# A change to a kernel

A Trainium2 kernel in raw Bass. Each change is traced through the code before it is run; then its result is given, and at the end why.

## The inputs

From the reference program:

~~~python
D_MODEL = 1024
BATCH = 1
SEQ = 256
DEPTH = 2
N_MIXERS = 2
N_SSM_LAYERS = (DEPTH + 1) // 2
N_ATT_LAYERS = DEPTH // 2
SSM_WIDTH = D_MODEL // 2
SSM_CH = 16
SSM_GROUPS = SSM_WIDTH // SSM_CH
SSM_STATE = 64
DT_MIN, DT_MAX = 1e-3, 1e-1
HEAD_DIM = 64
N_HEADS = D_MODEL // HEAD_DIM
N_KV_HEADS = N_HEADS // 4
KV_GROUP = N_HEADS // N_KV_HEADS
IDX_HEADS = max(4, D_MODEL // 128)
IDX_DIM = 64
TOPK_MAX = 256
Q_BLOCK = 128
ROPE_THETA = 10000.0
ATT_SPLITS = (N_HEADS * HEAD_DIM, N_KV_HEADS * HEAD_DIM, N_KV_HEADS * HEAD_DIM,
              IDX_HEADS * IDX_DIM, IDX_DIM, IDX_HEADS)
ATT_IN_COLS = sum(ATT_SPLITS)
D_FF = 4 * D_MODEL
NORM_EPS = 1e-6
DEPTH_2 = 1
SSD_EXPAND = 2
D_INNER = SSD_EXPAND * D_MODEL
SSD_HEAD_DIM = 64
SSD_HEADS = D_INNER // SSD_HEAD_DIM
SSD_GROUPS = 8
D_STATE = 128
SSD_CONV = 4
SSD_CHUNK = 128
SSD_CONV_DIM = D_INNER + 2 * SSD_GROUPS * D_STATE
SSD_NORM_GROUP = D_INNER // SSD_GROUPS
ATTN_WINDOWS = (128, 512, 2048)
ATTN_BLOCK = 128
def setup_inputs(seed=0):
    out = dict(first_inputs(seed))
    for name, value in second_inputs(seed + 1).items():
        if name != "x":
            out[name + "_2"] = value
    return out
def setup_inputs(seed=0):
    import zlib
    import numpy as np
    out = dict(_drawn_inputs(seed))
    spreads = {}
    factors = {'ssm_lam_re': 49.958,
     'norm1_g_2': 2.832,
     'ssd_conv_b_2': 8.0,
     'd_skip_2': 21.654,
     'ssd_norm_g_2': 4.318,
     'q_norm_g_2': 8.0,
     'k_norm_g_2': 8.0,
     'norm2_g_2': 3.214,
     'ffn_conv_b_2': 8.0}
    for name, (base, spread) in spreads.items():
        noise = np.random.default_rng([zlib.crc32(name.encode()), seed]).standard_normal(out[name].shape)
        drawn = base * np.exp(spread * noise) if base else spread * noise
        out[name] = __import__('jax').numpy.asarray(drawn.astype(out[name].dtype))
    for name, factor in factors.items():
        out[name] = (out[name] * factor).astype(out[name].dtype)
    return out
~~~

## The kernel

This version passes the check below. Parts that the changes do not touch are left out, as marked.

~~~python
import concourse.bass as bass
from concourse import mybir
from contextlib import ExitStack
import numpy as np
F32 = mybir.dt.float32
F32R = mybir.dt.float32r
BF16 = mybir.dt.bfloat16
I32 = mybir.dt.int32
ALU = mybir.AluOpType
ACT = mybir.ActivationFunctionType
AXIS = mybir.AxisListType
P = 128
SEQ = 256
TB = SEQ // P
D = 1024
KD = D // P
# ... lines 17 to 24 left out
NH, NKV, HD, IH, TOPK = 16, 4, 64, 8, 64
QW, KW, IW = NH * HD, NKV * HD, IH * HD
VOFF, QIOFF = QW + KW, QW + 2 * KW
KIOFF = QIOFF + IW
WIOFF = KIOFF + HD
ATT_COLS = WIOFF + IH
ATT_TAIL = ATT_COLS - 4 * 512
DIN, SG, SH, DSTATE = 2048, 8, 32, 128
# ... lines 33 to 42 left out
C_ID, C_UU, C_GT, C_NEGT, C_CAUS, C_DIL, C_COS, C_SIN, C_SEL, C_PAR = (
# ... lines 44 to 48 left out
JOBS1 = [(0, h0, 4) for h0 in (0, 1, 8, 9)] + [(1, h0, 2) for h0 in (0, 1, 4, 5, 8, 9, 12, 13)]
IJOBS = [(0, h0, 4) for h0 in (0, 1)] + [(1, h0, 2) for h0 in (0, 1, 4, 5)]
# ... lines 51 to 53 left out
P_ATT, P_B2, P_SSD, P_WOUT2 = 37, 82, 111, 143
# ... lines 55 to 68 left out
class Steps:
    def __init__(self, eng, sem):
        self.eng, self.sem, self.n, self.off = eng, sem, 0, 0
    def link(self, ins):
        ins.then_inc(self.sem, 1)
        self.n += 1
        self.eng.wait_ge(self.sem, self.off + self.n)
# ... lines 76 to 81 left out
def build(nc, ins, out):
    ctx = ExitStack()
    with ctx:
        def sb(name, shape, dt=F32):
            return ctx.enter_context(nc.sbuf_tensor(name, shape, dt))
        sems = {}
        def S(name):
            if name not in sems:
                sems[name] = ctx.enter_context(nc.semaphore(name))
            return sems[name]
# ... lines 92 to 94 left out
        XH = sb("XH", [P, KD, SEQ], F32R)
        XL = sb("XL", [P, KD, SEQ], F32R)
# ... lines 97 to 110 left out
        half = sb("half", [P, 24])
# ... lines 112 to 120 left out
        acc = ctx.enter_context(nc.psum_tensor("acc", [P, TB, D], F32))
        wk = ctx.enter_context(nc.psum_tensor("wk", [P, 4, 512], F32))
        accf = acc[:, :, :].rearrange("p a n -> p (a n)")
        def carve(at, *shape):
            n = int(np.prod(shape))
            v = arena[:, at:at + n]
            if len(shape) == 2:
                return v.rearrange("p (a b) -> p a b", a=shape[0])
            if len(shape) == 3:
                return v.rearrange("p (a b c) -> p a b c", a=shape[0], b=shape[1])
            return v
        ident = cst[:, C_ID:C_ID + P]
        cosT = cst[:, C_COS:C_COS + 128].rearrange("p (b d) -> p b d", b=TB)
        sinT = cst[:, C_SIN:C_SIN + 128].rearrange("p (b d) -> p b d", b=TB)
# ... lines 135 to 161 left out
        alog = sb("alog", [P, SH])
        dtb = sb("dtb", [P, SH])
        relu_b = carve(0, 2, 512)
        sq_b = carve(1024, 2, 512)
        pj = carve(0, TB, ATT_COLS)
        qT1 = carve(4240, 8, SEQ)
# ... lines 168 to 176 stand in the diff
        keep = carve(10640, TB, SEQ)
        p1 = carve(11152, 3, 512)
        pT1 = carve(12688, 2, 512)
        qk2 = carve(0, TB, AW)
        v2 = carve(3072, TB, AW)
        qT2 = carve(6144, 12, SEQ)
# ... lines 183 to 187 left out
        dt_tok = carve(14336, TB, SH)
        a_tok = carve(14400, TB, SH)
        sp1 = carve(14464, TB, SH)
        sp2 = carve(14528, TB, SH)
        sp3 = carve(14592, TB, SH)
# ... lines 193 to 222 left out
        wi_s = sb("wi_s", [P, TB, IH])
# ... lines 224 to 229 left out
        aw_in, aw_out = kview(ins["att_w_in"][0]), kview(ins["att_w_out"][0])
# ... lines 231 to 233 left out
        def _(sp):
            ring = Ring()
            def load(a, b, shape):
                first = ring.n < 2
                s, _, piece = ring.next()
                rows_k, n = shape
                for part, src in zip("ab", (a, b)):
                    if not first:
                        sp.wait_ge(S(f"lo_{part}"), piece - 1)
                    dst = raw[:, s % 2, "ab".index(part), 0:rows_k * n]
                    sp.dma_start(dst.rearrange("p (k n) -> p k n", n=n), src).then_inc(S(f"loaded_{part}{s % 2}"), 16)
            def up(w, c0):
                cs = bass.ds(c0, 256)
                load(w[:, 0:4, cs], w[:, 4:8, cs], (4, 256))
            def chunk4(w, c0):
                for kk in (0, 4):
                    cs = bass.ds(c0, 512)
                    load(w[:, kk:kk + 2, cs], w[:, kk + 2:kk + 4, cs], (2, 512))
            def down(w, k0):
                load(w[:, bass.ds(k0, 1), :], w[:, bass.ds(k0 + 1, 1), :], (1, 1024))
            def narrow(w, c0, n):
                load(w[:, 0:4, c0:c0 + n], w[:, 4:8, c0:c0 + n], (4, n))
# ... lines 256 to 260 left out
            def mlp(layer):
# ... lines 262 to 264 left out
                    up(w1[layer], i * 512 + 256)
                    down(w2[layer], i * 4)
                    up(w1[layer], i * 512 + 512)
                    down(w2[layer], i * 4 + 2)
                ring.leave((MC - 2) // 2)
                up(w1[layer], (MC - 1) * 256)
# ... lines 271 to 279 stand in the diff
            narrow(w_in2, DTOFF, SH)
            for off in (Q2OFF, V2OFF, K2OFF):
                for c in range(3):
                    chunk4(w_in2, off + 512 * c)
            for c in range(8):
                up(w_in2, GATEOFF + 256 * c)
# ... lines 286 to 302 left out
            for k in range(0, KD, 2):
# ... lines 304 to 313 left out
                gate_val(i * 2 + 2)
                down1(i * 2 + 1)
            ring.leave((FC - 2) // 2)
            gate_val(FC - 1)
            down1(FC - 2)
            down1(FC - 1)
# ... lines 320 to 326 stand in the diff
                return 1024 if (m in (42, 43) or (m % 2 == 0 and 2 <= m < 42)) else 2048
            return SMALL.get(n, 2048)
        def low_part(eng, tensor_tensor, ring, part, n):
            s, _, piece = ring.next()
            m = n // 2
            cs = slice(0, m) if part == "a" else slice(m, n)
# ... lines 333 to 338 stand in the diff
            link(eng.tensor_copy(e[:, :, 1, 1:2], sm5[:, 4, i0:i1].unsqueeze(2)))
            L = 1
            while L < SEQ:
                n = min(L, SEQ - 1 - L)
                er, ei = e[:, :, 0, 1:1 + n], e[:, :, 1, 1:1 + n]
                ur = e[:, :, 0, L:L + 1].to_broadcast([P, i1 - i0, n])
                ui = e[:, :, 1, L:L + 1].to_broadcast([P, i1 - i0, n])
                nr, ni = e[:, :, 0, L + 1:L + 1 + n], e[:, :, 1, L + 1:L + 1 + n]
                tmp = etmp[:, at:at + (i1 - i0) * n].rearrange("p (i t) -> p i t", i=i1 - i0)
                eng.tensor_tensor(nr, er, ur, ALU.mult)
                eng.tensor_tensor(ni, er, ui, ALU.mult)
                link(eng.tensor_tensor(tmp, ei, ui, ALU.mult))
                link(eng.tensor_tensor(nr, nr, tmp, ALU.subtract))
                link(eng.tensor_tensor(tmp, ei, ur, ALU.mult))
                link(eng.tensor_tensor(ni, ni, tmp, ALU.add))
                L *= 2
        @block.gpsimd
        def _(pool):
            ring = Ring()
            steps = Steps(pool, S("pool_step"))
            G = nc.gpsimd
            nc.gpsimd.memset(ones[:, :], 1.0).then_inc(S("ones_set"), 1)
            steps.link(G.memset(half[:, :], -0.5))
            def row_rstd(e):
                for tb in range(TB):
                    cs = slice(tb, tb + 1)
                    pool.wait_ge(S("ssq_ready"), TB * e + tb + 1)
                    steps.link(G.tensor_scalar(nv[:, cs], ssq[:, cs], 1.0 / D, EPS, ALU.mult, ALU.add))
                    G.tensor_tensor(rstd[:, cs], nv[:, cs], half[:, cs], ALU.pow).then_inc(S("rstd_ready"), 1)
            def upto(n):
                while ring.n <= n:
                    low_part(pool, nc.gpsimd.tensor_tensor, ring, "b", size(ring.n))
# ... lines 371 to 377 left out
            upto(1)
            pool.wait_ge(S("sin5_ready"), 1)
            turn_table(G, steps.link, E_SPLIT, ST, 1536)
            upto(3)
            for i in range(ST):
                b = i % 2
                pool.wait_ge(S("bu_read"), i + 1)
                G.tensor_tensor(rotB[:, b, 0, :], rotB[:, b, 1, :], rotB[:, b, 0, :], ALU.subtract)\
# ... lines 386 to 389 left out
                G.tensor_tensor(prod_im[:, b, 0, :], zz[:, b, 0, :], e_tab[:, i, 1, :], ALU.mult)
                G.tensor_tensor(prod_im[:, b, 1, :], zz[:, b, 1, :], e_tab[:, i, 0, :], ALU.mult)\
                    .then_inc(S("xi5_ready"), 1)
            upto(6)
            row_rstd(1)
            row_rstd(2)
            upto(8)
            upto(5)
            loop(7, 1, 9)
# ... lines 399 to 404 stand in the diff
            upto(P_ATT + 16)
            loop(7, 1, P_ATT + 17)
            upto(P_B2 + 1)
            row_rstd(7)
            row_rstd(8)
            upto(P_SSD + 5)
            with pool.Fori(0, 3) as i:
                ring.enter(i, 2)
                steps.enter(i, 0)
                for j in range(8):
                    low_part(pool, G.tensor_tensor, ring, "b", 2048)
            ring.leave(3)
            upto(P_WOUT2 + 5)
            row_rstd(9)
            upto(P_WOUT2 + 8)
            loop(9, 1, P_WOUT2 + 9)
            upto(P_WOUT2 + 4 + 43)
        @block.tensor
        def _(pe):
            ring = Ring()
            mm = nc.tensor.matmul
            def arrived():
                s, _, piece = ring.next()
                pe.wait_ge(S("lo_a"), piece + 1)
                pe.wait_ge(S("lo_b"), piece + 1)
                return s
            def used(ins):
                ins.then_inc(S("piece_done"), 1)
            def three(o, lh, ll, rh, rl, start, stop, skip=False):
                mm(o, lh, rh, start=start, stop=False, skip_group_check=skip)
                mm(o, lh, rl, start=False, stop=False, skip_group_check=skip)
                return mm(o, ll, rh, start=False, stop=stop, skip_group_check=skip)
            def ch_major(s, bank, paired=False):
                for j in range(2):
                    for k in range(KD):
                        w = (j * KD + k) * P if paired else k * 256 + j * P
                        last = three(wk[:, bank, j * SEQ:(j + 1) * SEQ], HI[:, s, w:w + P], LO[:, s, w:w + P],
                                     XH[:, k, :], XL[:, k, :], k == 0, k == KD - 1)
                return last
            def tok_major(s, outs, k0, kt, n, start, stop, xh=XH, xl=XL, skip=False):
                for tb in range(TB):
                    for k in range(kt):
                        ts = slice(tb * P, (tb + 1) * P)
                        last = three(outs(tb), xh[:, k0 + k, ts], xl[:, k0 + k, ts], HI[:, s, k * n:(k + 1) * n],
                                     LO[:, s, k * n:(k + 1) * n], start and k == 0, stop and k == kt - 1, skip)
                return last
            def clear_acc():
                for q in range(4):
                    mm(accf[:, q * 512:(q + 1) * 512], zero_bf[:, 0:P], zero_bf[:, :], start=True, stop=False,
                       skip_group_check=True)
            def down(s, tiles, last_group, kt=2):
                for tb in range(TB):
                    ts = slice(tb * P, (tb + 1) * P)
# ... lines 458 to 522 left out
            for i in range(ST):
# ... lines 524 to 528 left out
                for n, (c, x) in enumerate(((ct5[:, 0, q, js], prod_re[:, b, 0, :]), (ct5n[:, q, js], prod_re[:, b, 1, :]),
                                            (ct5[:, 1, q, js], prod_im[:, b, 0, :]), (ct5[:, 1, q, js], prod_im[:, b, 1, :]))):
                    last = mm(accf[js, q * 512:q * 512 + SEQ], c, x, start=(n == 0), stop=(n == 3))
# ... lines 532 to 535 left out
            s = arrived()
# ... lines 537 to 544 left out
            used(last)
            pe.wait_ge(S("z2_lo"), 2)
            clear_acc()
            for p in range(2):
                s = arrived()
                used(down(s, lambda kk: (XH[:, 4 + 2 * p + kk, :], XL[:, 4 + 2 * p + kk, :]), p == 1))
            def mlp(layer):
# ... lines 552 to 554 left out
                def mlp_up(c, par):
                    if not (isinstance(c, int) and c + base < 2):
                        pe.wait_ge(S("hid_read"), c + base - 1)
                    s = arrived()
                    used(ch_major(s, par))
                def mlp_down(c, par, end=False):
                    pe.wait_ge(S("hid_lo"), c + base + 1)
                    s = arrived()
                    used(down(s, lambda kk: (HH[:, par, kk, :], HL[:, par, kk, :]), end))
# ... lines 564 to 572 left out
                    ring.enter(i, 1)
                    turn(i * 2 + 2)
                ring.leave(MC // 2 - 2)
                mlp_up(MC - 1, 1)
                mlp_down(MC - 2, 0)
                mlp_down(MC - 1, 1, True)
# ... lines 579 to 632 stand in the diff
                for b in range(4):
# ... lines 634 to 639 stand in the diff
                for b in range(nh):
                    hd = h0 + 2 * b
                    o = 1024 + (n % 2) * 512 + b * P
                    for kb in range(tb + 1):
                        last = mm(accf[64 * (hd % 2):64 * (hd % 2) + 64, o:o + P],
                                  pj[:, kb, VOFF + (hd // 4) * 64:VOFF + (hd // 4) * 64 + 64],
# ... lines 646 to 657 stand in the diff
                s = arrived()
                used(down(s, lambda kk: (XH[:, 2 * p + kk, :], XL[:, 2 * p + kk, :]), p == 3))
            mlp(1)
            norm_transpose(4)
            xT_wait(4)
            s = arrived()
            used(tok_major(s, lambda tb: wk[:, tb, 0:SH], 0, KD, SH, True, True))
            def qk_transpose(c):
                j = c % 6 if c < 3 else c - 3
                pe.wait_ge(S("qk2_normed"), j + 1)
                for tb in range(TB):
# ... lines 669 to 671 left out
                    for b in range(4):
                        col = (c % 3) * 512 + b * P
                        last = nc.tensor.transpose(accf[:, (n % 2) * 512 + b * P:(n % 2) * 512 + (b + 1) * P],
                                                   qk2[:, tb, col:col + P], ident)
                    last.then_inc(S("qkT2_psum"), 1)
            for c in range(9):
# ... lines 678 to 683 left out
                for part in range(2):
                    s = arrived()
                    last = tok_major(s, lambda tb: wk[:, 2 * (c % 2) + tb, :], 4 * part, 4, 512, part == 0, part == 1)
                    used(last)
# ... lines 688 to 691 left out
            for n, (lhs, b) in enumerate(((UU, 0), (UU, 1), (GT, 0))):
                last = mm(accf[:, 1024 + n * 32:1024 + (n + 1) * 32], lhs, a_tok[:, b, :], start=True, stop=True)
            last.then_inc(S("cs_psum"), 1)
            gate_slot = [0]
            def gate_half(c, tb):
                if tb == 0:
                    if c >= 1:
                        pe.wait_ge(S("gate_read"), c)
                    gate_slot[0] = arrived()
                s = gate_slot[0]
                for k in range(KD):
                    ts = slice(tb * P, (tb + 1) * P)
                    last = three(accf[:, 1536 + tb * 256:1536 + (tb + 1) * 256], XH[:, k, ts], XL[:, k, ts],
                                 HI[:, s, k * 256:(k + 1) * 256], LO[:, s, k * 256:(k + 1) * 256], k == 0, k == KD - 1)
# ... lines 706 to 711 left out
            def scores2(n):
                hd, tb = JOBS2[n]
                K = P * (tb + 1)
                if n >= 2:
                    pe.wait_ge(S("s2_read"), n - 1)
                hs = slice(64 * (hd % 2), 64 * (hd % 2) + 64)
# ... lines 718 to 722 left out
            def transposed2(n):
                hd, tb = JOBS2[n]
# ... lines 725 to 730 left out
            def weighted2(n):
                hd, tb = JOBS2[n]
# ... lines 733 to 891 left out
        def _(act):
            ring = Ring()
            steps = Steps(act, S("act_step"))
# ... lines 895 to 904 left out
            with nc.allow_non_contiguous_dma(reason="two vectors of 32"):
                for dst, src in s5_loads(ins, rows, pair, braw, craw):
                    nc.scalar.dma_start(dst, src).then_inc(S("s5_in"), 16)
                nc.scalar.dma_start(cst[:, P:], ins["consts"][:, P:]).then_inc(S("consts_in"), 16)
                for dst, src in late_loads(ins, rows, alog, dtb):
                    nc.scalar.dma_start(dst, src).then_inc(S("late_in"), 16)
# ... lines 911 to 914 left out
            def hi_next():
# ... lines 916 to 919 left out
                for j, part in enumerate("ab"):
                    act.wait_ge(S(f"loaded_{part}{s % 2}"), k * 32 + (16 * (s // 2) + 16))
                    A(HI[:, s, j * m:(j + 1) * m], raw[:, s % 2, j, 0:m], ACT.Copy).then_inc(S(f"hi_{part}"), 1)
            def hi_to(n):
                while ring.n <= n:
                    hi_next()
            def done(n):
                act.wait_ge(S("piece_done"), n + 1)
# ... lines 928 to 936 left out
            def xT_high(n):
                for q in range(4):
                    tb, b = q // 2, q % 2
                    act.wait_ge(S("xT_psum"), 4 * n + q + 1)
                    A(XH[:, 4 * b:4 * b + 4, tb * P:(tb + 1) * P], wk[:, q, :].rearrange("p (k t) -> p k t", k=4),
                      ACT.Copy).then_inc(S("xT_hi"), 1)
# ... lines 943 to 952 left out
            A(pairb[:, :], accf[:, P:P + 32], ACT.Copy).then_inc(S("cols_ready"), 1)
# ... lines 954 to 980 left out
            hi_to(5)
            for q in range(4):
                act.wait_ge(S("yv_ready"), q + 1)
                steps.link(A(zf[:, q, :], yv[:, q, :], ACT.Gelu_apprx_tanh))
                A(XH[:, q, :], zf[:, q, :], ACT.Copy).then_inc(S("z_hi"), 1)
            act.wait_ge(S("glu_psum"), 1)
            for b in range(2):
                if b == 1:
                    done(2)
                A(gt5[:, 2 * b:2 * b + 2, :], wk[:, b, :].rearrange("p (j t) -> p j t", j=2), ACT.Tanh, scale=0.5)\
                    .then_inc(S("gt5_ready"), 1)
            for b in range(2):
                act.wait_ge(S("z2_ready"), b + 1)
                A(XH[:, 4 + 2 * b:6 + 2 * b, :], z2f[:, 2 * b:2 * b + 2, :], ACT.Copy, scale=0.5)\
                    .then_inc(S("z2_hi"), 1)
            hi_to(6)
            post(1, 4)
            def mlp(layer, first):
# ... lines 999 to 1001 left out
                def hidden(c, par, piece):
                    done(piece)
                    if not (isinstance(c, int) and c + base < 2):
                        act.wait_ge(S("hid_lo"), c + base - 1)
                    A(relu_b[:, par, :], wk[:, par, :], ACT.Relu).then_inc(S("hid_read"), 1)
# ... lines 1007 to 1009 left out
                hi_to(first + 3)
# ... lines 1011 to 1020 left out
                    ring.enter(i, 1)
                    turn(i * 2 + 2, i * 4 + (first + 5))
                ring.leave(MC // 2 - 2)
                hi_to(first + 2 * MC)
                hidden(MC - 1, 1, first + 2 * MC - 3)
                hi_to(first + 2 * MC + 1)
                post(2 + 2 * layer, first + 2 * MC - 1)
# ... lines 1028 to 1058 stand in the diff
                act.wait_ge(S("m1_ready"), n + 1)
                for b in range(nh):
                    s = p1[:, n % 3, b * K:(b + 1) * K]
                    last = A(s, s, ACT.Exp, bias=small[:, n % 2, 1, b:b + 1], scale=HD ** -0.5,
# ... lines 1063 to 1083 stand in the diff
            pre(3)
            xT_high(4)
            def qk_evac(c):
                gcol = pcol(2, R_QG if c < 3 else R_KG)
                dst, t = (qT2 if c < 3 else kT2), c % 3
                for tb in range(TB):
                    n = TB * (c if c < 3 else c - 3) + tb
                    act.wait_ge(S("qkT2_psum"), n + 1)
                    A(dst[:, 4 * t:4 * t + 4, tb * P:(tb + 1) * P],
                      accf[:, (n % 2) * 512:(n % 2 + 1) * 512].rearrange("p (b t) -> p b t", b=4), ACT.Copy,
                      scale=gcol).then_inc(S("qkT2_read"), 1)
            hi_to(P_B2 + 3)
            act.wait_ge(S("sp_arg"), 1)
            A(sp2[:, :, :], sp2[:, :, :], ACT.Exp).then_inc(S("sp_exp"), 1)
            for c in range(9):
                n = P_B2 + 1 + 2 * c + 1
                hi_to(n + 3)
                done(n)
                if 3 <= c < 6:
                    for tb in range(TB):
                        last = A(v2[:, tb, (c - 3) * 512:(c - 2) * 512], wk[:, 2 * (c % 2) + tb, :], ACT.Copy)
# ... lines 1105 to 1114 left out
            for n in range(3):
                last = A(gpall[:, :, G_NB + 4 * n:G_NB + 4 * n + 4],
                         accf[:, 1024 + n * 32:1024 + (n + 1) * 32].rearrange("p (g m) -> p g m", g=SG),
                         ACT.Copy, scale=(-1.0 if n < 2 else 1.0))
            last.then_inc(S("cs_read"), 1)
            hi_to(P_B2 + 22)
            def exps2(n):
                hd, tb = JOBS2[n]
                act.wait_ge(S("m2_ready"), n + 1)
                s = p2[:, n % 3, 0:3 * P * (tb + 1)]
                A(s, s, ACT.Exp, bias=small[:, n % 2, 1, 0:1], scale=HD ** -0.5,
                  accum_out=small[:, n % 2, 2, 0:1]).then_inc(S("e2_ready"), 1)
            def copies2(n):
                hd, tb = JOBS2[n]
                w = 3 * P * (tb + 1)
                act.wait_ge(S("pT2_psum"), n + 1)
                A(pT2[n % 2][:, 0:w], accf[:, 0:w], ACT.Copy).then_inc(S("pT2_ready"), 1)
            def o2_high(j):
                hd, tb = JOBS2[2 * j + 1]
                act.wait_ge(S("o2_psum"), j + 1)
                A(OH[:, hd // 2, tb * P:(tb + 1) * P], accf[:, 1024:1024 + P], ACT.Copy).then_inc(S("o2_hi"), 1)
            def gate_evac(c):
                done(P_B2 + 19 + c)
                dst = g_ssd if c < 4 else y
# ... lines 1139 to 1160 left out
            def ssd_step(g, par, piece, proj, ssd, fin, splits, first=False):
# ... lines 1162 to 1189 left out
                if fin:
                    act.wait_ge(S("yn_ready"), g - 1)
                    A(HH[:, par, :, :], yn[:, :, :], ACT.Copy).then_inc(S("Y_hi"), 1)
# ... lines 1193 to 1251 left out
            def ffn_hi(c, par):
                act.wait_ge(S("fh_ready"), c + 1)
                A(HH[:, par, 0, :], fhid[:, par, :], ACT.Copy).then_inc(S("f_hi"), 1)
# ... lines 1255 to 1274 left out
        def _(dve):
            ring = Ring()
            steps = Steps(dve, S("dve_step"))
            link = steps.link
            V = nc.vector
# ... lines 1280 to 1282 left out
            def lo_to(n):
                while ring.n <= n:
                    lo_next()
            def done(n):
                dve.wait_ge(S("piece_done"), n + 1)
# ... lines 1288 to 1299 left out
            def xT_low(n):
                for q in range(4):
                    tb, b = q // 2, q % 2
                    dve.wait_ge(S("xT_hi"), 4 * n + q + 1)
                    ks, ts = slice(4 * b, 4 * b + 4), slice(tb * P, (tb + 1) * P)
# ... lines 1305 to 1430 left out
            for j in range(2):
                TS(gpall[:, :, G_WX + j:G_WX + 8:2], cw[:, :, j:16:2].rearrange("p k g -> p g k"), 0.5, None, ALU.mult)
                TS(gpall[:, :, G_BX + j], cols[:, 2, R_CB + j:R_CB + 16:2], 0.5, None, ALU.mult)
                V.tensor_copy(gpall[:, :, G_NG + j], cols[:, 2, R_SN + j:R_SN + 16:2])
                V.tensor_copy(gpall[:, :, G_D + j], pairb[:, 16 + j:32:2])
# ... lines 1436 to 1439 left out
            for j, f in enumerate((0.5, 1.0)):
                for k in range(3):
                    blk, at = (3, k * 44) if k < 2 else (4, 0)
                    TS(fpall[:, :, 4 * j + k], cols[:, blk, at + FC * j:at + FC * (j + 1)], f, None, ALU.mult)
                last = TS(fpall[:, :, 4 * j + 3], cols[:, 2, R_FB + FC * j:R_FB + FC * (j + 1)], f, None, ALU.mult)
            link(last)
            lo_to(6)
            post(0, 1)
            def mlp(layer, first):
# ... lines 1449 to 1457 left out
                lo_to(first + 3)
                hidden(0, 0)
                with dve.Fori(0, (MC - 2) // 2) as i:
                    ring.enter(i, 1)
                    steps.enter(i, 2)
# ... lines 1463 to 1468 left out
                ring.leave((MC - 2) // 2)
                steps.leave((MC - 2) // 2)
                lo_to(first + 2 * MC)
                hidden(MC - 1, 1)
                lo_to(first + 2 * MC + 1)
                post(2 * layer + 1, 3 + 4 * layer)
# ... lines 1475 to 1503 stand in the diff
                sc, lf, kp = score[:, tb, 0:K], left[:, tb, 0:K], keep[:, tb, 0:K]
                for job, (jtb, h0, nh) in enumerate(IJOBS):
                    if jtb != tb:
                        continue
                    dve.wait_ge(S("rel_read"), job + 1)
                    for b in range(nh):
                        hd = h0 + 2 * b
                        r = rel[:, job % 2, b * K:(b + 1) * K]
                        w = wi_s[:, tb, hd:hd + 1]
                        ins_ = TS(sc, r, w, None, ALU.mult) if hd == 0 else STT(sc, r, w, sc, ALU.mult, ALU.add)
                        if b < nh - 1:
# ... lines 1515 to 1520 stand in the diff
                    link(V.max(top8[:, :], src))
                    link(V.match_replace(lf, top8[:, :], src, TAKEN))
# ... lines 1523 to 1528 stand in the diff
                dve.wait_ge(S("s1_psum"), n + 1)
                if n >= 3:
                    dve.wait_ge(S("pT1_psum"), n - 2)
                s = p1[:, n % 3, :].rearrange("p (a k) -> p a k", a=nh)
                TT(s, wk[:, n % 4, :].rearrange("p (a k) -> p a k", a=nh),
                   keep[:, tb, 0:K].unsqueeze(1).to_broadcast([P, nh, K]), ALU.add).then_inc(S("s1_read"), 1)
                dve.wait_ge(S("s1_read"), n + 1)
                link(V.tensor_reduce(small[:, n % 2, 0, 0:nh], s, AXIS.X, ALU.max))
                TS(small[:, n % 2, 1, 0:nh], small[:, n % 2, 0, 0:nh], -HD ** -0.5, None, ALU.mult)\
                    .then_inc(S("m1_ready"), 1)
            def normed1(n):
                tb, h0, nh = JOBS1[n]
                K = P * (tb + 1)
                dve.wait_ge(S("e1_ready"), n + 1)
                link(V.reciprocal(small[:, n % 2, 3, 0:nh], small[:, n % 2, 2, 0:nh]))
                s = p1[:, n % 3, :].rearrange("p (a k) -> p a k", a=nh)
                TT(s, s, small[:, n % 2, 3, 0:nh].unsqueeze(2).to_broadcast([P, nh, K]), ALU.mult)\
                    .then_inc(S("p1_ready"), 1)
            def o1_low(n):
                tb, h0, nh = JOBS1[n]
                dve.wait_ge(S("o1_hi"), n + 1)
                o = 1024 + (n % 2) * 512
                ts = slice(tb * P, (tb + 1) * P)
                hs = slice(64 * (h0 % 2), 64 * (h0 % 2) + 64)
                TT(XL[hs, h0 // 2:h0 // 2 + nh, ts], accf[hs, o:o + nh * P].rearrange("p (a t) -> p a t", t=P),
# ... lines 1554 to 1566 stand in the diff
            pre(4, 8)
            xT_low(4)
            lo_to(P_B2 + 3)
            done(P_B2)
            for tb in range(TB):
                last = TT(sp1[:, tb, :], wk[:, tb, 0:SH], dtb[:, :], ALU.add)
# ... lines 1573 to 1578 left out
            link(V.reciprocal(sp3[:, :, :], sp3[:, :, :]))
# ... lines 1580 to 1592 left out
            for tb in range(TB):
                for at, t in ((G_DT, dt_tok), (G_A, a_tok)):
                    last = V.tensor_copy(gpall[:, :, at + 4 * tb:at + 4 * tb + 4],
                                         t[:, tb, :].rearrange("p (g m) -> p g m", g=SG))
            link(last)
            def head_norm(c):
                j, t = (c if c < 3 else c - 3), c % 3
                dve.wait_ge(S("qk2_sq"), j + 1)
                link(V.tensor_reduce(hv2[:, :], sqh[:, j % 2, :].rearrange("p (a d) -> p a d", d=HD), AXIS.X, ALU.add))
                link(TS(hv2[:, :], hv2[:, :], 1.0 / HD, EPS, ALU.mult, ALU.add))
                rsqrt(hv2[:, :], ht2[:, :], hr2[:, :])
                for tb in range(TB):
                    last = TT(qk2[:, tb, t * 512:(t + 1) * 512].rearrange("p (a d) -> p a d", d=HD),
                              wk[:, 2 * (c % 2) + tb, :].rearrange("p (a d) -> p a d", d=HD),
                              hr2[:, 8 * tb:8 * tb + 8].unsqueeze(2).to_broadcast([P, 8, HD]), ALU.mult)
                last.then_inc(S("qk2_normed"), 1)
            for c in range(9):
                lo_to(P_B2 + 1 + 2 * c + 1 + 3)
                if not 3 <= c < 6:
                    head_norm(c)
            lo_to(P_B2 + 22)
            def masked2(n):
                hd, tb = JOBS2[n]
                K = P * (tb + 1)
# ... lines 1617 to 1621 left out
                TT(s.rearrange("p (g k) -> p g k", g=3), wkf[:, o:o + 3 * K].rearrange("p (g k) -> p g k", g=3),
                   dilm[:, :, SEQ - K:SEQ], ALU.add).then_inc(S("s2_read"), 1)
# ... lines 1624 to 1627 left out
            def normed2(n):
                hd, tb = JOBS2[n]
# ... lines 1630 to 1633 left out
            def o2_low(j):
                hd, tb = JOBS2[2 * j + 1]
                ts = slice(tb * P, (tb + 1) * P)
# ... lines 1637 to 1660 left out
            V.memset(bcpad[:, :, 0:3], 0.0).then_inc(S("merged_attn"), 1)
# ... lines 1662 to 1668 left out
            def ssd_step(g, par, proj, ssd, fin, splits, first=False):
# ... lines 1670 to 1713 left out
                if ssd:
                    dve.wait_ge(S("CB_psum"), g)
                    V.tensor_copy(cbs[:, :], wk[:, 3, 0:384]).then_inc(S("CB_read"), 1)
# ... lines 1717 to 1844 left out
    for at, name in ((R_QG, "q_norm_g_2"), (R_KG, "k_norm_g_2")):
        for part in range(2):
            loads.append((rows[at:at + 1, 2, 64 * part:64 * part + 64], ins[name]))
    return loads
def constants():
# ... lines 1850 to 1860 left out
    half = HD // 2
# ... lines 1862 to 1864 left out
    for b in range(TB):
        ts = slice(b * P, (b + 1) * P)
# ... lines 1867 to 1893 left out
~~~

## The check

Each version is built for the chip and then run in the instruction-level simulator with its race detector on. The run must end, and the outputs must be finite and agree with the reference within bounds. A version can fail by a data race, a semaphore race, a deadlock, NaN or inf, wrong values, a read of memory that it has not written, or a refusal by the build. The simulator fills memory that was never written with NaN and refuses most reads of bytes that still belong to an earlier tile.

## Change 1, to the kernel above

~~~diff
--- before.py
+++ after.py
@@ -168,9 +168,9 @@
         kT1 = carve(6288, 4, SEQ)
         qiT = carve(7312, 4, SEQ)
         kiT = carve(8336, SEQ)
-        rope1 = carve(8592, 1280)
-        rope2 = carve(9872, 1280)
         roped = carve(11152, TB, 2176)
+        rope_i = carve(9616, 2, 576)
+        rope_q, rope_k = y[:, 0, :].rearrange("p (u n) -> p u n", u=2), y[:, 1, 0:512].rearrange("p (u n) -> p u n", u=2)
         rel = carve(8592, 2, 512)
         score = carve(9616, TB, SEQ)
         left = carve(10128, TB, SEQ)
@@ -271,9 +271,10 @@
                 down(w2[layer], 2 * MC - 4)
                 down(w2[layer], 2 * MC - 2)
             mlp(0)
-            for c in range(4):
+            chunk4(aw_in, QIOFF)
+            narrow(aw_in, KIOFF, ATT_TAIL)
+            for c in range(3):
                 chunk4(aw_in, 512 * c)
-            narrow(aw_in, 2048, ATT_TAIL)
             for k in range(0, KD, 2):
                 down(aw_out, k)
             mlp(1)
@@ -320,7 +321,7 @@
             sp.wait_ge(S("out_ready"), 1)
             sp.dma_start(out[0].rearrange("(b p) n -> p b n", p=P), y[:, :, :]).then_inc(S("out_stored"), 16)
             sp.wait_ge(S("out_stored"), 16)
-        SMALL = {P_ATT + 8: 8 * ATT_TAIL, P_B2: 8 * SH}
+        SMALL = {P_ATT + 2: 8 * ATT_TAIL, P_B2: 8 * SH}
         def size(n):
             if n >= P_WOUT2 + 4:
                 m = n - P_WOUT2 - 4
@@ -333,6 +334,21 @@
             eng.wait_ge(S(f"hi_{part}"), piece + 1)
             tensor_tensor(LO[:, s, cs], raw[:, s % 2, "ab".index(part), 0:m], HI[:, s, cs].bitcast(F32),
                           ALU.subtract).then_inc(S(f"lo_{part}"), 1)
+        def rotate(eng, link, work, x, heads, tb, outs):
+            r1, r2 = (work[:, u, 0:heads * HD].rearrange("p (a d) -> p a d", d=HD) for u in range(2))
+            eng.tensor_tensor(r1, x, cosT[:, tb, :].unsqueeze(1).to_broadcast([P, heads, HD]), ALU.mult)
+            eng.tensor_tensor(r2[:, :, 0:32], x[:, :, 32:64], sinT[:, tb, 0:32].unsqueeze(1).to_broadcast([P, heads, 32]),
+                              ALU.mult)
+            link(eng.tensor_tensor(r2[:, :, 32:64], x[:, :, 0:32],
+                                   sinT[:, tb, 32:64].unsqueeze(1).to_broadcast([P, heads, 32]), ALU.mult))
+            for o in outs:
+                last = eng.tensor_tensor(o, r1, r2, ALU.add)
+            return last
+        def heads_of(t, tb, c0, heads):
+            return t[:, tb, c0:c0 + heads * HD].rearrange("p (a d) -> p a d", d=HD)
+        def doubled(tb, c0, heads):
+            v = roped[:, tb, c0:c0 + heads * 2 * HD].rearrange("p (a u d) -> p a u d", u=2, d=HD)
+            return [v[:, :, u, :] for u in range(2)]
         def turn_table(eng, link, i0, i1, at):
             e = e_tab[:, i0:i1]
             eng.tensor_copy(e[:, :, 0, 1:2], sm5[:, 5, i0:i1].unsqueeze(2))
@@ -399,6 +415,14 @@
             upto(P_ATT + 1)
             row_rstd(3)
             row_rstd(4)
+            upto(P_ATT + 7)
+            for c in range(2):
+                pool.wait_ge(S("pj_read"), 3 + c)
+                for tb in range(TB):
+                    rotate(G, steps.link, rope_q, heads_of(pj, tb, c * 512, 8), 8, tb, [heads_of(roped, tb, c * 512, 8)])\
+                        .then_inc(S("q_roped"), 1)
+                    pool.wait_ge(S("q_roped"), TB * c + tb + 1)
+                upto(P_ATT + 8)
             upto(P_ATT + 14)
             row_rstd(5)
             row_rstd(6)
@@ -579,54 +603,74 @@
             mlp(0)
             norm_transpose(2)
             xT_wait(2)
-            for c in range(4):
-                if c >= 2:
-                    pe.wait_ge(S("pj_read"), c - 1)
-                for half in range(2):
-                    s = arrived()
-                    last = tok_major(s, lambda tb: wk[:, 2 * (c % 2) + tb, :], 4 * half, 4, 512, half == 0, half == 1)
-                    used(last)
-            pe.wait_ge(S("pj_read"), 3)
-            s = arrived()
-            used(tok_major(s, lambda tb: wk[:, tb, 0:ATT_TAIL], 0, KD, ATT_TAIL, True, True))
-            for tb in range(TB):
-                pe.wait_ge(S("rope_ready"), tb + 1)
-                for job in range(5):
-                    n = 5 * tb + job
-                    if n >= 4:
-                        pe.wait_ge(S("qkT_read"), n - 3)
-                    else:
-                        pe.wait_ge(S("pj_read"), 5)
-                    for b in range(1 if job == 4 else 4):
-                        c = (job * 4 + b) * P
-                        last = nc.tensor.transpose(wk[:, n % 4, b * P:(b + 1) * P], roped[:, tb, c:c + P], ident)
-                    last.then_inc(S("qkT_psum"), 1)
-            pe.wait_ge(S("qkT_read"), 10)
-            for job, (tb, h0, nh) in enumerate(IJOBS):
-                if job >= 4:
-                    pe.wait_ge(S("rel_read"), job - 3)
+            def proj1(e, part):
+                if e >= 2 and part == 0:
+                    pe.wait_ge(S("pj_read"), e - 1)
+                s = arrived()
+                used(tok_major(s, lambda tb: wk[:, 2 * (e % 2) + tb, :], 4 * part, 4, 512, part == 0, part == 1))
+            def tile_transpose(n, blocks):
+                if n >= 2:
+                    pe.wait_ge(S("qkT_read"), n - 1)
+                for b, (tb, c) in enumerate(blocks):
+                    last = nc.tensor.transpose(accf[:, (n % 2) * 512 + b * P:(n % 2) * 512 + (b + 1) * P],
+                                               roped[:, tb, c:c + P], ident)
+                last.then_inc(S("qkT_psum"), 1)
+            def row4(tb, c):
+                return [(tb, c + b * P) for b in range(4)]
+            def index(job):
+                tb, h0, nh = IJOBS[job]
+                if job >= 2:
+                    pe.wait_ge(S("rel_read"), job - 1)
                 K = P * (tb + 1)
                 for b in range(nh):
                     hd = h0 + 2 * b
                     hs = slice(64 * (hd % 2), 64 * (hd % 2) + 64)
-                    last = mm(wk[:, job % 4, b * K:(b + 1) * K], qiT[hs, hd // 2, tb * P:(tb + 1) * P],
-                              kiT[hs, 0:K], start=True, stop=True)
+                    o = 1024 + (job % 2) * 512 + b * K
+                    last = mm(accf[:, o:o + K], qiT[hs, hd // 2, tb * P:(tb + 1) * P], kiT[hs, 0:K], start=True, stop=True)
                 last.then_inc(S("rel_psum"), 1)
+            proj1(0, 0)
+            proj1(0, 1)
+            s = arrived()
+            used(tok_major(s, lambda tb: wk[:, 2 + tb, 0:ATT_TAIL], 0, KD, ATT_TAIL, True, True))
+            proj1(2, 0)
+            pe.wait_ge(S("i_roped"), 2)
+            tile_transpose(0, row4(0, 1536))
+            tile_transpose(1, row4(1, 1536))
+            tile_transpose(2, [(0, 2048), (1, 2048)])
+            proj1(2, 1)
+            pe.wait_ge(S("qkT_read"), 3)
+            index(0)
+            index(1)
+            proj1(3, 0)
+            index(2)
+            index(3)
+            proj1(3, 1)
+            pe.wait_ge(S("q_roped"), 2)
+            tile_transpose(3, row4(0, 0))
+            tile_transpose(4, row4(1, 0))
+            index(4)
+            index(5)
+            proj1(4, 0)
+            proj1(4, 1)
+            pe.wait_ge(S("q_roped"), 4)
+            tile_transpose(5, row4(0, 512))
+            tile_transpose(6, row4(1, 512))
+            pe.wait_ge(S("k_roped"), 2)
+            tile_transpose(7, row4(0, 1024))
+            tile_transpose(8, row4(1, 1024))
+            pe.wait_ge(S("qkT_read"), 9)
             def scores1(n):
                 tb, h0, nh = JOBS1[n]
                 K = P * (tb + 1)
                 if n >= 4:
                     pe.wait_ge(S("s1_read"), n - 3)
-                else:
-                    pe.wait_ge(S("rel_read"), 6)
                 for b in range(nh):
                     hd = h0 + 2 * b
                     hs = slice(64 * (hd % 2), 64 * (hd % 2) + 64)
                     last = mm(wk[:, n % 4, b * K:(b + 1) * K], qT1[hs, hd // 2, tb * P:(tb + 1) * P],
                               kT1[hs, hd // 4, 0:K], start=True, stop=True)
                 last.then_inc(S("s1_psum"), 1)
-            def weighted1(n):
-                tb, h0, nh = JOBS1[n]
+            def transposed1(n):
                 pe.wait_ge(S("p1_ready"), n + 1)
                 if n >= 2:
                     pe.wait_ge(S("pT1_ready"), n - 1)
@@ -634,6 +678,8 @@
                     last = nc.tensor.transpose(accf[:, (n % 2) * 512 + b * P:(n % 2) * 512 + (b + 1) * P],
                                                p1[:, n % 3, b * P:(b + 1) * P], ident)
                 last.then_inc(S("pT1_psum"), 1)
+            def weighted1(n):
+                tb, h0, nh = JOBS1[n]
                 pe.wait_ge(S("pT1_ready"), n + 1)
                 if n >= 2:
                     pe.wait_ge(S("o1_lo"), n - 1)
@@ -646,12 +692,16 @@
                                   pT1[:, n % 2, (b * (tb + 1) + kb) * P:(b * (tb + 1) + kb + 1) * P],
                                   start=(kb == 0), stop=(kb == tb))
                 last.then_inc(S("o1_psum"), 1)
+            N1 = len(JOBS1)
             scores1(0)
             scores1(1)
-            for n in range(len(JOBS1)):
-                if n + 2 < len(JOBS1):
+            for n in range(N1 + 1):
+                if n + 2 < N1:
                     scores1(n + 2)
-                weighted1(n)
+                if n < N1:
+                    transposed1(n)
+                if n >= 1:
+                    weighted1(n - 1)
             pe.wait_ge(S("o1_lo"), len(JOBS1))
             clear_acc()
             for p in range(4):
@@ -1028,31 +1078,52 @@
             mlp(0, 5)
             pre(1)
             xT_high(2)
-            for c in range(5):
-                n = min(P_ATT + 2 * c + 1, P_ATT + 8)
-                hi_to(n + 3)
-                done(n)
-                w = 512 if c < 4 else ATT_TAIL
+            def evac1(e, last_piece):
+                done(last_piece)
+                c0, w = ((QIOFF, 512), (KIOFF, ATT_TAIL), (0, 512), (512, 512), (1024, 512))[e]
                 for tb in range(TB):
-                    b = 2 * (c % 2) + tb
-                    last = A(pj[:, tb, c * 512:c * 512 + w], wk[:, b, 0:w], ACT.Copy)
+                    last = A(pj[:, tb, c0:c0 + w], wk[:, 2 * (e % 2) + tb, 0:w], ACT.Copy)
                 last.then_inc(S("pj_read"), 1)
-            hi_to(P_ATT + 12)
-            for n in range(10):
-                tb, job = n // 5, n % 5
+            def tile_evac(n, dst):
                 act.wait_ge(S("qkT_psum"), n + 1)
-                dst = [qT1[:, 0:4], qT1[:, 4:8], kT1, qiT, None][job]
-                ts = slice(tb * P, (tb + 1) * P)
-                if job == 4:
-                    last = A(kiT[:, ts], wk[:, n % 4, 0:P], ACT.Copy)
-                else:
-                    last = A(dst[:, :, ts], wk[:, n % 4, :].rearrange("p (b t) -> p b t", b=4), ACT.Copy)
-                last.then_inc(S("qkT_read"), 1)
-            for job in range(6):
+                b, t = dst.shape[1], dst.shape[2]
+                A(dst, accf[:, (n % 2) * 512:(n % 2) * 512 + b * t].rearrange("p (b t) -> p b t", b=b), ACT.Copy)\
+                    .then_inc(S("qkT_read"), 1)
+            def index_relu(job):
                 act.wait_ge(S("rel_psum"), job + 1)
                 if job >= 2:
                     act.wait_ge(S("rel_used"), job - 1)
-                A(rel[:, job % 2, :], wk[:, job % 4, :], ACT.Relu).then_inc(S("rel_read"), 1)
+                A(rel[:, job % 2, :], accf[:, 1024 + (job % 2) * 512:1536 + (job % 2) * 512], ACT.Relu)\
+                    .then_inc(S("rel_read"), 1)
+            hi_to(P_ATT + 4)
+            evac1(0, P_ATT + 1)
+            hi_to(P_ATT + 5)
+            evac1(1, P_ATT + 2)
+            hi_to(P_ATT + 6)
+            tile_evac(0, qiT[:, :, 0:P])
+            tile_evac(1, qiT[:, :, P:SEQ])
+            tile_evac(2, kiT[:, :].rearrange("p (b t) -> p b t", b=TB))
+            hi_to(P_ATT + 7)
+            evac1(2, P_ATT + 4)
+            index_relu(0)
+            index_relu(1)
+            hi_to(P_ATT + 8)
+            index_relu(2)
+            index_relu(3)
+            hi_to(P_ATT + 9)
+            evac1(3, P_ATT + 6)
+            hi_to(P_ATT + 10)
+            tile_evac(3, qT1[:, 0:4, 0:P])
+            tile_evac(4, qT1[:, 0:4, P:SEQ])
+            index_relu(4)
+            index_relu(5)
+            hi_to(P_ATT + 11)
+            evac1(4, P_ATT + 8)
+            tile_evac(5, qT1[:, 4:8, 0:P])
+            tile_evac(6, qT1[:, 4:8, P:SEQ])
+            tile_evac(7, kT1[:, :, 0:P])
+            tile_evac(8, kT1[:, :, P:SEQ])
+            hi_to(P_ATT + 12)
             def exps1(n):
                 tb, h0, nh = JOBS1[n]
                 K = P * (tb + 1)
@@ -1063,21 +1134,25 @@
                              accum_out=small[:, n % 2, 2, b:b + 1])
                 last.then_inc(S("e1_ready"), 1)
             def copies1(n):
+                act.wait_ge(S("pT1_psum"), n + 1)
+                A(pT1[:, n % 2, :], accf[:, (n % 2) * 512:(n % 2 + 1) * 512], ACT.Copy).then_inc(S("pT1_ready"), 1)
+            def o1_high(n):
                 tb, h0, nh = JOBS1[n]
-                act.wait_ge(S("pT1_psum"), n + 1)
-                if n >= 2:
-                    act.wait_ge(S("o1_psum"), n - 1)
-                A(pT1[:, n % 2, :], accf[:, (n % 2) * 512:(n % 2 + 1) * 512], ACT.Copy).then_inc(S("pT1_ready"), 1)
                 act.wait_ge(S("o1_psum"), n + 1)
                 o = 1024 + (n % 2) * 512
                 hs = slice(64 * (h0 % 2), 64 * (h0 % 2) + 64)
                 A(XH[hs, h0 // 2:h0 // 2 + nh, tb * P:(tb + 1) * P],
                   accf[hs, o:o + nh * P].rearrange("p (a t) -> p a t", t=P), ACT.Copy).then_inc(S("o1_hi"), 1)
+            N1 = len(JOBS1)
             exps1(0)
-            for n in range(len(JOBS1)):
-                if n + 1 < len(JOBS1):
-                    exps1(n + 1)
-                copies1(n)
+            exps1(1)
+            for n in range(N1 + 1):
+                if n < N1:
+                    copies1(n)
+                if n + 2 < N1:
+                    exps1(n + 2)
+                if n >= 1:
+                    o1_high(n - 1)
             hi_to(P_ATT + 14)
             post(3, P_ATT + 12)
             mlp(1, P_ATT + 13)
@@ -1475,29 +1550,17 @@
             mlp(0, 5)
             pre(2, 4)
             xT_low(2)
-            lo_to(P_ATT + 12)
-            dve.wait_ge(S("pj_read"), 5)
+            lo_to(P_ATT + 4)
+            dve.wait_ge(S("pj_read"), 1)
+            for tb in range(TB):
+                link(rotate(V, link, rope_i, heads_of(pj, tb, QIOFF, IH), IH, tb, [heads_of(roped, tb, 1536, IH)]))
+            lo_to(P_ATT + 5)
+            dve.wait_ge(S("pj_read"), 2)
+            for tb in range(TB):
+                rotate(V, link, rope_i, heads_of(pj, tb, KIOFF, 1), 1, tb, doubled(tb, 2048, 1)).then_inc(S("i_roped"), 1)
+                dve.wait_ge(S("i_roped"), tb + 1)
             link(TS(wi_s[:, :, :], pj[:, :, WIOFF:WIOFF + IH], (IH ** -0.5) * (HD ** -0.5), None, ALU.mult))
-            for tb in range(TB):
-                for c0, nh in ((0, 20), (QIOFF, 9)):
-                    x = pj[:, tb, c0:c0 + nh * HD].rearrange("p (a d) -> p a d", d=HD)
-                    r1 = rope1[:, 0:nh * HD].rearrange("p (a d) -> p a d", d=HD)
-                    r2 = rope2[:, 0:nh * HD].rearrange("p (a d) -> p a d", d=HD)
-                    TT(r1, x, cosT[:, tb, :].unsqueeze(1).to_broadcast([P, nh, HD]), ALU.mult)
-                    TT(r2[:, :, 0:32], x[:, :, 32:64], sinT[:, tb, 0:32].unsqueeze(1).to_broadcast([P, nh, 32]), ALU.mult)
-                    link(TT(r2[:, :, 32:64], x[:, :, 0:32], sinT[:, tb, 32:64].unsqueeze(1).to_broadcast([P, nh, 32]),
-                            ALU.mult))
-                    nq = nh - (4 if nh == 20 else 1)
-                    at = 0 if nh == 20 else 1536
-                    TT(roped[:, tb, at:at + nq * HD], rope1[:, 0:nq * HD], rope2[:, 0:nq * HD], ALU.add)
-                    for dup in range(2):
-                        o = roped[:, tb, at + nq * HD:at + nq * HD + (nh - nq) * 2 * HD]\
-                            .rearrange("p (a u d) -> p a u d", u=2, d=HD)[:, :, dup, :]
-                        last = TT(o, r1[:, nq:nh, :], r2[:, nq:nh, :], ALU.add)
-                    if nh == 20:
-                        link(last)
-                last.then_inc(S("rope_ready"), 1)
-                dve.wait_ge(S("rope_ready"), tb + 1)
+            lo_to(P_ATT + 7)
             caus = cst[:, C_CAUS:C_CAUS + P]
             for tb in range(TB):
                 K = P * (tb + 1)
@@ -1515,6 +1578,8 @@
                             link(ins_)
                     ins_.then_inc(S("rel_used"), 1)
                     dve.wait_ge(S("rel_used"), job + 1)
+                    if job == 3:
+                        lo_to(P_ATT + 8)
                 link(TT(sc[:, K - P:K], sc[:, K - P:K], caus, ALU.add))
                 src = sc
                 for _ in range(TOPK // 8):
@@ -1523,6 +1588,11 @@
                     src = lf
                 link(TS(kp, lf, -2e38, NEG, ALU.is_gt, ALU.mult))
                 link(TT(kp[:, K - P:K], kp[:, K - P:K], caus, ALU.add))
+            dve.wait_ge(S("pj_read"), 5)
+            for tb in range(TB):
+                rotate(V, link, rope_k, heads_of(pj, tb, QW, NKV), NKV, tb, doubled(tb, QW, NKV)).then_inc(S("k_roped"), 1)
+                dve.wait_ge(S("k_roped"), tb + 1)
+            lo_to(P_ATT + 12)
             def masked1(n):
                 tb, h0, nh = JOBS1[n]
                 K = P * (tb + 1)
@@ -1554,13 +1624,15 @@
                    XH[hs, h0 // 2:h0 // 2 + nh, ts].bitcast(F32), ALU.subtract).then_inc(S("o1_lo"), 1)
             N1 = len(JOBS1)
             masked1(0)
-            for n in range(N1):
+            masked1(1)
+            normed1(0)
+            for n in range(N1 + 1):
                 if n + 1 < N1:
-                    masked1(n + 1)
-                normed1(n)
+                    normed1(n + 1)
+                if n + 2 < N1:
+                    masked1(n + 2)
                 if n >= 1:
                     o1_low(n - 1)
-            o1_low(N1 - 1)
             lo_to(P_ATT + 14)
             post(2, 5)
             mlp(1, P_ATT + 13)
~~~

### Trace

**Step 1. Hunks in order.**
- Arena: `rope1`/`rope2` go. `rope_i` sits at 9616, and `rope_q`, `rope_k` are views of `y`.
- SP: the load order becomes QI chunk, tail, then chunks 0, 512, 1024.
- `SMALL` key moves to `P_ATT + 2`. New helpers are `rotate`, `heads_of`, `doubled`.
- Pool: `upto(P_ATT + 7)`, then q rotation after `pj_read` 3 and 4, raising `q_roped`, with `upto(P_ATT + 8)`.
- PE: projections interleave with transposes (accf banks 0,1) and index matmuls (accf banks 2,3). `scores1` loses its `rel_read` 6 wait, and `weighted1` is split.
- ACT: `evac1`, `tile_evac`, `index_relu` interleave with `hi_to`. `copies1` loses an `o1_psum` wait and `o1_high` is separate.
- DVE: rotates i, then index scoring with `lo_to(P_ATT + 8)` at job 3, then k rotation after `pj_read` 5, then `lo_to(P_ATT + 12)`. The softmax loop is reordered.

**Step 2. Arena.** ATT_COLS = 1024+256+256+512+64+8 = 2120, so `pj` is 0..4240. `rel` is 8592..9616, `score` 9616..10128, `left` ..10640, `keep` ..11152. `rope_i` takes 1152 words, 9616..10768, over score, left and the start of keep. All of these are written by DVE, and the rotations end in a `link` or `dve.wait_ge(S("i_roped"), tb + 1)` before scoring starts. `roped` columns are q 0..1024, doubled k 1024..1536, qi 1536..2048, doubled ki 2048..2176, matching the transposes' offsets. `rope_q` and `rope_k` lie in different rows of `y`. Earlier users of `y` are in left-out lines.

**Step 3. Piece numbers.** `chunk4` issues two loads. The QI chunk is +0,+1; the tail +2; chunk 0 is +3,+4; chunk 512 is +5,+6; chunk 1024 is +7,+8; `aw_out` is +9..+12. `SMALL` at +2 fits, as do `evac1`'s last pieces +1,+2,+4,+6,+8. `mlp(1, P_ATT+13)` still fits.

**Step 4. PSUM reuse.** Do the projections overwrite unread banks? e=2 uses wk 0,1 after `pj_read` 1; e=3 uses 2,3 after `pj_read` 2; e=4 uses 0,1 after `pj_read` 3. Tile n uses accf bank n%2 and waits `qkT_read` n−1, which is the evacuation of tile n−2. Index job n waits `rel_read` n−1 for bank 2+n%2. Does `scores1(0..3)` still have an ordering against wk's readers? PE passes `k_roped` 2, and DVE raised it only after `pj_read` 5, so `evac1(4)` and `evac1(3)` precede it.

**Step 5. `copies1` without its wait.** `pT1[:, n % 2]` was read by `weighted1(n-2)`. On ACT, iteration n−1 ran `o1_high(n-2)`, whose `o1_psum` wait is n−1. That orders the overwrite.

**Step 6. Piece ring: the rule.** SP does `sp.wait_ge(S(f"lo_{part}"), piece - 1)` before loading into `raw[:, s % 2, ...]`. Load k therefore needs the low parts of pieces through k−2. ACT's `hi_next` waits for `loaded_{part}` of its piece, so ACT may lead the low parts by at most two pieces. Part "b" is Pool's. The body of `lo_next` is left out, but `low_part` has parts "a" and "b", Pool passes "b", and DVE drives `lo_to`, so "a" is DVE's.

**Step 7. The lead, first trips.** ACT `hi_to(+4)` needs lo +2, and DVE's `lo_to(+4)` comes first in this phase. `hi_to(+5)` needs +3. After `evac1(1)`, `hi_to(+6)` needs +4. `hi_to(+7)` needs +5: DVE does `lo_to(P_ATT + 5)` after `pj_read` 1, already raised, and Pool runs on to +7. Here PE has finished +3 (`proj1(2, 0)`) before waiting `i_roped`, so HI slot reuse is not blocked by that wait.

**Step 8. Middle trip.** `evac1(2)` raises `pj_read` 3, and `index_relu(0)`, `(1)` follow. `hi_to(+8)` needs lo +6; DVE reaches `lo_to(+7)` before scoring. Relus 2 and 3 need `rel_used` 1 and 2, which DVE gives from jobs 0 and 1. `hi_to(+9)` needs lo +7, satisfied on DVE and Pool. `evac1(3)` raises `pj_read` 4. `hi_to(+10)` needs lo +8: DVE has `if job == 3: lo_to(P_ATT + 8)`, and Pool does `upto(P_ATT + 8)` after its first q rotation, gated only by `pj_read` 3. The lead is exactly two here.

**Step 9. Last trip.** ACT then runs tiles 3 and 4, `index_relu(4)`, `(5)`, then `hi_to(P_ATT + 11)`, then `evac1(4, P_ATT + 8)`. Does something process low "a" of +9 before that? P_ATT = 37, so piece +11 is 48, and SP's load waits `lo_a` ≥ 47. After `lo_to(P_ATT + 8)` DVE has processed pieces 0..45, so `lo_a` = 46. DVE next handles jobs 4 and 5 and the top-k, none of which calls `lo_to`. It then stands at `dve.wait_ge(S("pj_read"), 5)`; `lo_to(P_ATT + 12)` follows that wait and the k rotation.

`pj_read` 5 is raised only by `evac1(4)`, the fifth call. The cycle is: ACT at `hi_to(+11)` waits for the load of 48; SP waits for `lo_a` 47; DVE waits for `pj_read` 5; `pj_read` 5 sits behind ACT's wait. Pool can supply `lo_b` through `upto(P_ATT + 14)`, but not "a".

**Step 10. Can the cycle be escaped?** The `first = ring.n < 2` exemption covers only pieces 0 and 1. PE can finish +7 and +8, since both low parts exist, but neither raises `lo_a` or `pj_read`. PE then stops at `k_roped` 2, which DVE has not raised. The replaced code put `lo_to(P_ATT + 12)` before the `pj_read` 5 wait, so DVE kept pace; that protection is gone.

**Step 11. Other risks.** Pool's `rotate` has SBUF operands only, and its q writes are gated by `q_roped` waits before `rope_q` is reused. No earlier certain fault appears in the printed lines. Left-out users of `y` remain a lesser doubt.

**Step 12. Forecast.** The cycle in step 9 depends on no timing: on every schedule `lo_a` stays at 46 while SP needs 47. The expected first failure is a hang in the attention projection, just before the K/V evacuation, with ACT, SP, DVE and PE waiting on one another.

Verdict before the run: it deadlocks (chance of passing: 4 in 100).

### Result

The version deadlocked.

~~~text
DeadlockException: Deadlock detected!
simulate(): machine quiescent with 35 timeline(s) still parked — deadlock:
  core 0 I-1018: parked on SemWait { wait: SyncWait { sync_type: semaphore, id: 112, ant_name: Some("hi_b"), wait_mode: sem_ge_imm, wait_value: Some(49), wait_reg: None }, receive_overhead_ns: 35 }
  core 0 I-202: parked on SemWait { wait: SyncWait { sync_type: semaphore, id: 104, ant_name: Some("lo_a"), wait_mode: sem_ge_imm, wait_value: Some(47), wait_reg: None }, receive_overhead_ns: 0 }
  core 0 I-2511: parked on SemWait { wait: SyncWait { sync_type: semaphore, id: 151, ant_name: Some("k_roped"), wait_mode: sem_ge_imm, wait_value: Some(2), wait_reg: None }, receive_overhead_ns: 12 }
[cut]
~~~

## Trying a fix

Step 9 found this fault: `lo_a` 47 is the SP load of piece 48, `k_roped` 2 is PE's wait, and `hi_b` 49 is Pool's low part of that piece. The message is cut, so the other waits are not shown. DVE must supply piece 46 before `pj_read` 5.

~~~diff
--- before.py
+++ after.py
@@ -1589,4 +1589,5 @@
                 link(TS(kp, lf, -2e38, NEG, ALU.is_gt, ALU.mult))
                 link(TT(kp[:, K - P:K], kp[:, K - P:K], caus, ALU.add))
+            lo_to(P_ATT + 9)
             dve.wait_ge(S("pj_read"), 5)
             for tb in range(TB):
~~~

ACT makes the high part of piece 46 before `evac1(3)`, so the added call can finish and raise `lo_a` to 47. SP then loads piece 48, ACT passes `hi_to(P_ATT + 11)` and raises `pj_read` 5. The total of pieces stays the same, and `lo_to(P_ATT + 12)` does the rest. The reordered softmax traces clean in the printed lines; left-out users of `y` are the main remaining risk. Chance of passing: 85 in 100.

The patched version passed the check.

The run confirms that low part "a" of piece 46 was what the hang lacked; the patched version was not run on a chip. The patch cures the fault: `lo_to(P_ATT + 9)` only brings forward work that `lo_to(P_ATT + 12)` did later. It puts that piece ahead of the K rotation, and the whole interleaving stays. From the code, raising the `job == 3` call to `P_ATT + 9` would likely serve too.

## Why change 1 failed

The deciding rule is in SP's `load`: ACT's conversion may run at most two pieces ahead of the low parts. Before the change, DVE's `lo_to(P_ATT + 12)` stood ahead of its wait for the fifth `pj_read`, so the low parts kept pace.

A chip would hang too (not run). The Trainium skill's page on debugging hangs lists an unsatisfiable set of semaphore waits as a cause.

The trace in hindsight. Step 9 decided it, and its numbers recount. One phrase in step 8 is false: Pool's `upto(P_ATT + 8)` is "gated only by `pj_read` 3". `low_part` also waits for `hi_b` of at least 46, which ACT's `hi_to(P_ATT + 8)` raises, so the conclusion stands.

Step 6 rested on the left-out `lo_next` for part "a" being DVE's; the pass after a `lo_to` call was added on DVE bears it out. Step 9's point that Pool can supply `lo_b` holds as far as the load of piece 48 needs it; in the hang Pool then stops at piece 48, whose high part ACT never converts. Step 12's phrase that ACT, SP, DVE and PE wait "on one another" is loose: the cycle is ACT, SP and DVE, while PE waits on DVE and holds none of them up. Step 11's doubt over users of `y` is met by the patched version's simulator pass, which settles nothing about a chip.

To carry over. When projection evacuations are interleaved with weight-piece conversions, compare at each conversion call the piece it reaches with the low parts already issued by each engine. Check that no engine must wait, before the low parts that the conversion's load needs, on something queued behind that conversion.
